# A change to a kernel

A Trainium2 kernel in Tile. Each change is traced through the code before it is run; then its result is given, and at the end why.

## The inputs

From the reference program:

~~~python
D_MODEL = 1024
BATCH = 1
SEQ = 512
DEPTH = 2
CTX_LEN = 256
GRID_W = 64
N_MIXERS = 2
N_LAYERS_A = (DEPTH + 1) // 2
N_LAYERS_B = DEPTH // 2
BRANCH_WIDTH = D_MODEL
DA_HEAD_DIM = 64
DA_HEADS = BRANCH_WIDTH // (2 * DA_HEAD_DIM)
DA_QK_WIDTH = DA_HEADS * 2 * DA_HEAD_DIM
DA_IN_WIDTH = 2 * DA_QK_WIDTH + 2 * BRANCH_WIDTH
GQ_HEAD_DIM = 128
GQ_HEADS = BRANCH_WIDTH // GQ_HEAD_DIM
GQ_KV_HEADS = 2
GQ_Q_WIDTH = GQ_HEADS * GQ_HEAD_DIM
GQ_KV_WIDTH = GQ_KV_HEADS * GQ_HEAD_DIM
GQ_IN_WIDTH = GQ_Q_WIDTH + 2 * GQ_KV_WIDTH + BRANCH_WIDTH
ROPE_THETA = 10000.0
Q_BLOCK = 128
NORM_EPS = 1e-6
kernel_name = "hybrid_diffattn_gqa_prefix_backbone"
_drawn_inputs = setup_inputs
def setup_inputs(seed: int = 0) -> dict:
    key = jax.random.key(seed)
    ks = jax.random.split(key, 16)
    f32 = jnp.float32
    D = D_MODEL
    s_in = D ** -0.5
    return {
        "x": jax.random.normal(ks[0], (BATCH, SEQ, D), f32),
        "c": jax.random.normal(ks[1], (BATCH, D), f32),
        "ctx": jax.random.normal(ks[2], (BATCH, CTX_LEN, D), f32),
        "c_ctx": jax.random.normal(ks[3], (D,), f32),
        "ada_w": jax.random.normal(ks[4], (DEPTH, D, 3 * D), f32) * (0.5 * s_in),
        "ada_b": jax.random.normal(ks[5], (DEPTH, 3 * D), f32) * 0.01,
        "pre_g": 1.0 + 0.05 * jax.random.normal(ks[6], (DEPTH, D), f32),
        "post_g": 1.0 + 0.05 * jax.random.normal(ks[7], (DEPTH, D), f32),
        "w_out": jax.random.normal(ks[8], (DEPTH, BRANCH_WIDTH, D), f32) * (BRANCH_WIDTH ** -0.5),
        "a_w_in": jax.random.normal(ks[9], (N_LAYERS_A, D, DA_IN_WIDTH), f32) * s_in,
        "a_lambda": jax.random.normal(ks[10], (N_LAYERS_A, 4, DA_HEAD_DIM), f32) * 0.1,
        "a_subln_g": 1.0 + 0.05 * jax.random.normal(ks[11], (N_LAYERS_A, 2 * DA_HEAD_DIM), f32),
        "b_w_in": jax.random.normal(ks[12], (N_LAYERS_B, D, GQ_IN_WIDTH), f32) * s_in,
        "b_qk_g": 1.0 + 0.05 * jax.random.normal(ks[13], (N_LAYERS_B, 2, GQ_HEAD_DIM), f32),
    }
def setup_inputs(seed=0):
    import zlib
    import numpy as np
    out = dict(_drawn_inputs(seed))
    spreads = {}
    factors = {'post_g': 2.771, 'a_subln_g': 3.446, 'b_qk_g': 8.0}
    for name, (base, spread) in spreads.items():
        noise = np.random.default_rng([zlib.crc32(name.encode()), seed]).standard_normal(out[name].shape)
        drawn = base * np.exp(spread * noise) if base else spread * noise
        out[name] = __import__('jax').numpy.asarray(drawn.astype(out[name].dtype))
    for name, factor in factors.items():
        out[name] = (out[name] * factor).astype(out[name].dtype)
    return out
~~~

## The kernel

This version passes the check below. Parts that the changes do not touch are left out, as marked.

~~~python
# ... lines 1 to 10 stand in the diff
ALU = mybir.AluOpType
AX = mybir.AxisListType
PSUM = bass.MemoryType.PSUM
P = 128
D = 1024
KT = 8
S = 512
C = 256
T = 768
NT = 6
NQ = 4
# ... lines 22 to 25 left out
HOT = 500
RUN = 20000
# ... lines 28 to 30 left out
ACCN = (0, 0, 3, 3, 3, 3, 3, 3)
ACD = 5.0
FILL1 = (('z', 0), ('q', 2), ('q', 1), ('z', 2), ('z', 1), ('q', 3), ('z', 3), ('z', 4), ('z', 5), ('z', 7), ('z', 6))
# ... lines 34 to 40 stand in the diff
KVE = (0, 1, 0, 1)
KV = (('k', 0), ('k', 1), ('k', 2), ('k', 3), ('t', 4), ('v', 0), ('v', 1), ('t', 5), ('k', 4), ('c', 0), ('v', 2), ('k', 5), ('c', 1), ('g', 0), ('c', 2), ('c', 3), ('v', 3), ('g', 0), ('g', 0), ('v', 5), ('g', 0), ('c', 4), ('v', 4), ('g', 0), ('c', 5), ('g', 0), ('g', 0), ('g', 0))
# ... lines 43 to 62 left out
PRI = (-100, 0, 400, 0)
# ... lines 64 to 67 left out
EN1 = 'p'
ESW = 'v'
# ... lines 70 to 81 stand in the diff
    ada_w: bass.AP,
    ada_bT: bass.AP,
    ada_b: bass.AP,
    pre_gT: bass.AP,
    post_g: bass.AP,
    w_out: bass.AP,
    a_w: bass.AP,
    a_lam: bass.AP,
    a_sub: bass.AP,
    b_w: bass.AP,
    b_qk_g: bass.AP,
    rope_a: bass.AP,
# ... lines 94 to 109 stand in the diff
    scs = [ps1.tile([P, 2, 512], F32, tag=f"sc{i}", name=f"sc{i}", bufs=1) for i in range(2)]
    lru, held = list(range(4)), {}
    def trp():
        i = lru.pop(0)
        lru.append(i)
        return banks[i]
    def pj(n):
        i = lru.pop(0)
        o = banks[i][:, :n]
        held[id(o)] = (o, i)
        return o
    def close(o):
        lru.append(held.pop(id(o))[1])
    def sc2():
        scs.append(scs.pop(0))
# ... lines 125 to 129 left out
    def pv_mm(o, vh, vl, c, ah, al, kt, first, last):
        terms = [(v, a, e) for v, a in ((vh, ah), (vl, ah), (vh, al)) for e in range(2)]
# ... lines 132 to 138 stand in the diff
    nc.vector.tensor_copy(ones_r, ones)
    eps = con.tile([P, 1], F32, name="eps")
    nc.vector.memset(eps, EPS)
    mhalf = con.tile([P, 2], F32, name="mhalf")
    nc.vector.memset(mhalf, -0.5)
    for _ in range(NWARM):
        nc.tensor.matmul(banks[3][:, :P], ones, ones, start=True, stop=True)
    ccol = con.tile([P, 2, KT], F32, name="ccol")
    nc.sync.dma_start(ccol, c_col)
    pre = con.tile([P, 2, KT], F32, name="pre")
# ... lines 149 to 156 left out
        nc.scalar.activation(a, a, AF.Ln, bias=1.0)
# ... lines 158 to 181 left out
    def wsplit(src, eng, pool, slot, key):
        r = wp.tile([P, 1024], F32, tag="raw", name=nm("raw"), bufs=2)
        nc.sync.dma_start(r if len(src.shape) == 2 else r.rearrange("p (k n) -> p k n", k=src.shape[1]), src)
        hi, lo = w_pair(pool, slot, key)
# ... lines 186 to 194 left out
    class WStream:
        def __init__(self):
            self.items, self.ready, self.pools, self.own = [], {}, [[wp, list(range(WBUFS)), WBUFS, None]], {}
        def add(self, key, src, eng):
            self.items.append((key, src, eng))
# ... lines 200 to 204 left out
        def fill(self):
            while self.items:
                key, src, eng = self.items[0]
# ... lines 208 to 214 left out
        def get(self, key):
            return self.ready.pop(key)
# ... lines 217 to 224 left out
        def extend(self, pool, bufs, keys=None):
# ... lines 226 to 230 left out
    def add_wout(layer):
        for c, n in (OUTC, OUTC1)[layer]:
            per = 1024 // n
            for k in range(KT // per):
                src = w_out[layer, k * per * P:(k + 1) * per * P, c:c + n].rearrange("(k p) n -> p k n", p=P)
# ... lines 236 to 242 left out
    for kind, h in fill0:
        a_keys += {"qk": [(h, 0), (h, 1)], "v": [(h, 2), (h + 1, 2)], "z": [(h, 3)]}[kind]
# ... lines 245 to 249 left out
    for kind, i in [("q", 0)] + fill1:
        for g in (2 * i, 2 * i + 1) if kind == "q" else (12 + i,):
# ... lines 252 to 262 stand in the diff
    def add(gen):
        fillq.append(gen)
        return gen
    def piece():
        i = 0
        while i < min(len(fillq), AHEAD):
            try:
                cost = next(fillq[i])
            except StopIteration:
                fillq.pop(i)
# ... lines 273 to 280 left out
        while fillq and (gen is None or gen in fillq):
            ok_ = piece()
            assert ok_ or not fillq or (gen is not None and gen not in fillq)
    class Step:
        def __init__(self, f, cost, lag=(), at=0.0, ready=None, hot=True):
            self.f, self.cost, self.lag, self.at, self.ready, self.hot, self.t = f, cost, list(lag), at, ready, hot, None
        def due(self):
# ... lines 288 to 292 left out
            if self.ready is not None:
                q = self.ready()
                r = 1e9 if q is None else max(r, q)
            return r
    def flow(layer, streams):
        streams = [list(q) for q in streams]
        while any(streams):
            due, i = min((q[0].due(), i) for i, q in enumerate(streams) if q)
            if due > clock[0] and piece():
                continue
            assert due < 1e8
# ... lines 304 to 310 stand in the diff
            clock[0] += step.cost
            step.t = clock[0]
    def chunk(layer, tstep, mstep, kts, after, ts, ms):
        for i, kt in enumerate(kts):
            t = Step(lambda kt=kt: tstep(kt), 0.44, [(s_, LA[layer]) for s_ in after])
            if i:
                t.lag.append((ts[-1], LT[layer]))
            if len(ms) >= AB:
                t.lag.append((ms[-AB], 0.0))
            m = Step(lambda kt=kt: mstep(kt), 0.65, [(t, LM[layer])])
# ... lines 321 to 324 left out
    def colsum(o, src, parts):
        hi, lo = parts
        nc.scalar.copy(hi, src)
        nc.gpsimd.tensor_tensor(lo, src, f32(hi), ALU.subtract)
        nc.tensor.matmul(o, ones_r, hi, start=True, stop=False)
        nc.tensor.matmul(o, ones_r, lo, start=False, stop=True)
# ... lines 331 to 343 left out
    def run(gen):
        for _ in gen:
            pass
    def out_proj(o, ghi, glo, w, m, n, lo=0, hi=KT):
# ... lines 348 to 361 left out
    def mod_cols(layer, half, which, psrc):
        for v in range(2):
            src = psrc(v)
            dst = mods[:, layer, v, which, half * 4:half * 4 + 4]
            b = abT[:, layer, which, half * 4:half * 4 + 4]
            if which == 0:
                nc.vector.tensor_tensor(dst, src, b, ALU.add)
            else:
# ... lines 370 to 376 stand in the diff
    halves = ((0, 384), (384, 768))
    def proj_fm(o, w, n_lo, n_hi, k_lo=0, k_hi=KT):
        whi, wlo = w
        for kt in range(k_lo, k_hi):
# ... lines 381 to 392 stand in the diff
    sel32 = cp.tile([P, 2], F32, name="sel32", bufs=1)
    nc.vector.tensor_reduce(sel32, ident.rearrange("p (j r) -> p r j", j=4)[:, 0:2, :], AX.X, ALU.add)
    selb = [cp.tile([P, P], F32, name=f"selb{v}", bufs=1) for v in range(2)]
    for v in range(2):
        nc.vector.tensor_copy(selb[v], sel32[:, v:v + 1].to_broadcast([P, P]))
    preb = cp.tile([P, KT], F32, name="preb", bufs=1)
    nc.vector.scalar_tensor_tensor(preb, abT[:, 0, 1, :], 1.0, pre[:, 0, :], ALU.add, ALU.mult)
    def cols4(o, g, ts):
        prev = None
        for j in (3, 2, 1, 0):
            with after(prev):
                prev = nc.tensor.matmul(
# ... lines 405 to 445 left out
    def raw_tile():
        return wp.tile([P, 1024], F32, tag="raw", name=nm("raw"), bufs=2)
# ... lines 448 to 464 left out
        for j, (hi, lo) in enumerate((wq, wk0)):
# ... lines 466 to 468 left out
    def v_split(half, rv):
        hi, lo = wv0[half]
# ... lines 471 to 490 left out
    def x_tile(t):
# ... lines 492 to 496 left out
        pt = [sc2()] if t < NQ else [trp(), trp()]
        for kt in range(KT):
            o = pt[0][:, kt // 4, :] if t < NQ else pt[kt // 4]
            nc.tensor.transpose(o[:, (kt % 4) * P:(kt % 4 + 1) * P], xs[t][:, kt * P:(kt + 1) * P], ident)
        for j in range(2):
            src = (pt[0][:, j] if t < NQ else pt[j]).rearrange("p (k n) -> p k n", k=4)
            dst = xnt[:, 4 * j:4 * j + 4, t * P:(t + 1) * P]
            if XE[t] >> j & 1:
                nc.scalar.copy(dst, src)
            else:
# ... lines 507 to 513 stand in the diff
        if v == 0:
            hhi[kt], hlo[kt] = htile(), htile()
        a, b = ((0, 512), (512, 768))[v]
        hf = st.tile([P, 512], F32, tag="hf", name=nm("hf"), bufs=2)[:, :b - a]
        s_, h_ = mods[:, 0, v, 1, kt:kt + 1], mods[:, 0, v, 0, kt:kt + 1]
        if EHF[v][kt] == "a":
            nc.scalar.activation(hf, xnt[:, kt, a:b], AF.Identity, scale=s_, bias=h_)
        else:
            VP[EHF[v][kt]].tensor_scalar(hf, xnt[:, kt, a:b], s_, h_, ALU.mult, ALU.add)
        nc.scalar.activation(hhi[kt][:, a:b], xnt[:, kt, a:b], AF.Identity, scale=s_, bias=h_)
# ... lines 524 to 577 left out
    for pr in range(NQT):
        kts = (2 * pr, 2 * pr + 1)
        if pr + 1 < NQT:
# ... lines 581 to 607 left out
            if pr:
                run(v_part(kts, (2, 3)))
            run(qk_part(kts, 1))
            run(v_part(kts, (4, 5)))
        else:
            for i in range(2):
                for j in range(2):
                    run(qk_part(kts, j, (i,)))
# ... lines 616 to 622 stand in the diff
        def grp_load(i):
            if i < len(groups):
                layer, sec, g = groups[i]
                t = loaded[i] = t0.tile([P, 4, 512], F32, tag="araw", name=nm("araw"), bufs=1)
                nc.sync.dma_start(
                    t, ada_w[layer, g * 512:(g + 1) * 512, sec * 512:(sec + 1) * 512].rearrange("(k p) n -> p k n", p=P))
        def grp_mm(i):
            layer, sec, g = groups[i]
            t = loaded.pop(i)
            o = trp()
            prev = None
            for j in range(4):
                with after(prev):
                    prev = nc.tensor.matmul(o[32 * j:32 * j + 32, :], s32[:, 4 * g + j, :], t[:, j, :], start=True, stop=True)
# ... lines 637 to 643 left out
        def ada1_finish(layer, sec):
            r = rows.pop((layer, sec))
# ... lines 646 to 649 left out
            mod_cols(layer, sec % 2, sec // 2, lambda v: ov_[:, v, :])
        qk, pend, qk_t = {}, {}, {}
        vt = {}
# ... lines 653 to 662 stand in the diff
            if a == 0:
                sw = t0.tile([P, 512], F32, tag="tmp", name=nm("sw"), bufs=3)
                for j in range(2):
                    nc.scalar.dma_start(sw[j:P:2, :], r[1 - j:P:2, :512])
                eng.tensor_tensor(r[:, :512], r[:, :512], rope[:, 0, :], ALU.mult)
                VP[ESW].tensor_tensor(sw, sw, rope[:, 1, :], ALU.mult)
                eng.tensor_tensor(r[:, :512], r[:, :512], sw, ALU.add)
        def qk_split_(h, rr, eng=nc.gpsimd):
            qk[h] = tuple(t0.tile([P, T], F32R, tag=f"qk{i}", name=nm("qk"), bufs=1) for i in range(4))
            for r, hi, lo in ((rr[0], *qk[h][:2]), (rr[1], *qk[h][2:])):
                nc.scalar.copy(hi, r)
                eng.tensor_tensor(lo, r, f32(hi), ALU.subtract)
        def qr_tile():
            return t0.tile([P, T], F32, tag="qr", name=nm("qr"), bufs=4)
# ... lines 677 to 741 left out
        def s_units(h, qts):
            res = []
            def unit(qt):
                k0, nk = (0, T) if qt < NQ else (512, C)
                l, ps_ = small(2), []
                if nk == T:
                    sc = [sc2(), sc2()]
                else:
                    if h < KT - 1 or qt == NQ:
                        sts["sc"] = sc2()
                    sc = [sts["sc"]] * 2
# ... lines 753 to 755 left out
                prev = None
                for j in range(nk // w):
                    c = slice(k0 + j * w, k0 + j * w + w)
                    for i, (a, b) in enumerate(((qh, kh_), (qh, kl_), (ql, kh_))):
                        for m in (1, 0):
                            r = slice(m * 64, m * 64 + 64)
                            with after(prev), chained(prev):
                                prev = nc.tensor.matmul(
                                    sc[m][:, j if nk == T else m, :w], a[r, tok], b[r, c], start=i == 0, stop=i == 2)
                for m in range(2):
# ... lines 766 to 772 stand in the diff
                    r = l[:, m:m + 1]
                    nc.vector.reciprocal(r, r)
                    if m == 0:
                        scaled(EP0, pt, pt, r)
                    else:
                        nc.vector.tensor_tensor(r, r, nlam, ALU.mult)
                        nc.vector.scalar_tensor_tensor(ps_[0], pt, r, ps_[0], ALU.mult, ALU.add)
                        res.append(ps_[0])
            def unit_ctx():
                sc = [sc2(), sc2()]
                qh, ql, kh_, kl_ = qk[h]
                prev = None
                for qt in (NQ, NQ + 1):
                    tok = slice(qt * P, (qt + 1) * P)
                    for i, (a, b) in enumerate(((qh, kh_), (qh, kl_), (ql, kh_))):
                        for m in (1, 0):
                            r = slice(m * 64, m * 64 + 64)
                            with after(prev), chained(prev):
                                prev = nc.tensor.matmul(
                                    sc[m][:, qt - NQ, :C], a[r, tok], b[r, S:T], start=i == 0, stop=i == 2)
                l = [small(2), small(2)]
                pts = []
# ... lines 795 to 801 stand in the diff
                    nc.vector.reciprocal(l[m], l[m])
                    if m:
# ... lines 804 to 813 left out
            cost = 1.2 if qts[0] < NQ else 0.5
            return res, [Step(lambda qt=qt: unit(qt), cost) for qt in qts]
        def pv_steps(h, at, ch, after, ts, ms):
            kts = range(6) if ch < 2 else range(4, 6)
            st = {}
            def tstep(kt):
# ... lines 820 to 824 left out
                if h == 0 and ch == 0 and kt == 0:
                    t0.tile([P, 8], F32, name="pad_a")
# ... lines 827 to 876 left out
            r = wp.tile([P, 1024], F32, tag="raw", name=nm("raw"), bufs=2)
# ... lines 878 to 880 left out
        hp.tile([P, 8], F32, name="pad_h", bufs=1)
# ... lines 882 to 914 left out
        for kind, i in fill0:
# ... lines 916 to 929 left out
        def wrap(step, before=None, after=None):
# ... lines 931 to 938 left out
        def out_early():
# ... lines 940 to 945 left out
            for ms in ((0, 1), (2, 3), (4, 5)):
                while ms[0] == 2 and KT - 1 not in sdone:
                    yield None
                if ms[0] < NQ:
                    sc = sc2()
# ... lines 951 to 960 left out
        for h in range(KT):
            per = ATT + DL0[h] + sum(7.7 if f[0] == 'z' else 15.4 for f in HF0[h] if f != ('qk', 1))
            span = per - GAP0
            lo, hi = sum(ACCN[:h]), sum(ACCN[:h + 1])
            for i in range(lo, min(hi, len(A_))):
                A_[i].at = at_ + per * (i - lo + 0.5) / (hi - lo)
            for ch in range(3):
                at, u = s_units(h, (2 * ch, 2 * ch + 1))
# ... lines 969 to 995 left out
            else:
                for a, b, i in ((0, 512, -2), (512, 768, -1)):
                    X_.append(Step(lambda a=a, b=b: subln_last(a, b), 0.9, [(M_[i], 2.5)], ready=lambda: clock[0] if len(ghi) >= KT - 1 else None))
            at_ += per
        for st_ in A_[sum(ACCN):]:
            st_.at = at_
        add(out_early())
        flow(0, [S_, T_, M_, X_, A_])
# ... lines 1004 to 1010 stand in the diff
        sl = slice(t * P, (t + 1) * P)
        for kt in range(KT):
# ... lines 1013 to 1015 left out
            yield 3 * 256 / 2400.0
    x1 = [h1p.tile([P, D], F32, name=f"x1_{t}", bufs=1) for t in range(NQ)]
    gate1 = h1p.tile([P, D], F32, name="gate1")
    order = (0, 1, 2, 3, 4, 5)
# ... lines 1020 to 1026 stand in the diff
    gacc = h1p.tile([P, D], F32, name="gacc")
    for m, t in ((0, gate1), (1, gacc)):
        nc.sync.dma_start(t, xc[m * P:(m + 1) * P, :])
    gloads = []
    def gate1_load(i):
        half, k2 = divmod(i, 4)
        gw = bp.tile([P, 1024], F32, tag="gw", name=nm("gw"), bufs=2)
        nc.sync.dma_start(
            gw.rearrange("p (k n) -> p k n", k=2),
            ada_w[1, k2 * 256:(k2 + 1) * 256, 2 * D + half * 512:2 * D + half * 512 + 512].rearrange("(k p) n -> p k n", p=P),
# ... lines 1037 to 1054 left out
        nc.scalar.activation(jk, src, AF.Square, scale=D ** -0.5, accum_out=dst)
# ... lines 1056 to 1100 left out
    def h1_tr(m, j):
# ... lines 1102 to 1108 left out
        for k in range(4):
            kt = j * 4 + k
            src, s_, h_ = tr[:, k * P:(k + 1) * P], mods[:, 1, v, 1, kt:kt + 1], mods[:, 1, v, 0, kt:kt + 1]
# ... lines 1112 to 1118 left out
    for i, m in enumerate(order):
        o = pj(n)
        run(out_proj(o, ghi, glo, w, m, n, 0, 4))
        if i >= 2:
            h1_tr(order[i - 2], 0)
        run(out_proj(o, ghi, glo, w, m, n, 4, 8))
        resid_a(m, o)
        if i >= 2:
            h1_tr(order[i - 2], 1)
# ... lines 1128 to 1134 stand in the diff
        gq = t1p.tile([P, 2, P], F32, name="gq")
        nc.scalar.dma_start(gq, b_qk_g.partition_broadcast(P))
        cosb = ropeb[:, 0, :].rearrange("p (t d) -> p t d", t=4)
        sinb = ropeb[:, 1, :].rearrange("p (t d) -> p t d", t=4)
        kh = t1p.tile([P, 2, T], F32R, name="kh")
        kl = t1p.tile([P, 2, T], F32R, name="kl")
        t1p.tile([P, 8], F32, name="pad_v")
        vh = t1p.tile([P, NT, 256], F32R, name="vh")
        vl = t1p.tile([P, NT, 256], F32R, name="vl")
        def rope_tok(dst, src, t):
# ... lines 1145 to 1164 left out
        late, ktr = [], []
        for i in range(2):
            gate1_load(i)
        def k_tr(m, kr):
            tr = trp()
            for j in range(2):
                nc.tensor.transpose(tr[:, j * P:(j + 1) * P], kr[:, j * P:(j + 1) * P], ident)
            tv = tr[:, :256].rearrange("p (j n) -> p j n", j=2)
            sl = slice(m * P, (m + 1) * P)
# ... lines 1174 to 1186 stand in the diff
            ktr.append((m, kr))
        wv = None
        for what, m in KV:
# ... lines 1190 to 1192 left out
            elif what == "c":
                k_tr(*ktr.pop(0))
            elif what == "g":
                gate1_acc()
            else:
# ... lines 1198 to 1200 left out
                run(proj_tok(o, wk if what == "k" else wv, m))
                if late:
                    k_rope(*late.pop())
                if what == "k":
                    late.append((m, o, head_rstd(o)))
                else:
                    nc.scalar.copy(vh[:, m, :], o)
                    nc.vector.tensor_tensor(vl[:, m, :], o, f32(vh[:, m, :]), ALU.subtract)
# ... lines 1209 to 1215 stand in the diff
        for j in range(2):
            nc.gpsimd.tensor_tensor(
# ... lines 1218 to 1220 left out
        def q_proj(p):
            while not ws.has(2 * p, 2 * p + 1):
                yield None
            w = (ws.get(2 * p), ws.get(2 * p + 1))
            qr = []
            for m in range(NQ):
                o = pj(256)
# ... lines 1228 to 1234 stand in the diff
            ws.release(2 * p, 2 * p + 1)
            qlate[p] = qr
            q_t[p] = clock[0]
        qlate, q_t = {}, {}
        def q_tr(p, j):
            qr = qlate[p]
            tr = trp()
            for m in range(NQ):
                nc.tensor.transpose(tr[:, m * P:(m + 1) * P], qr[m][:, j * P:(j + 1) * P], ident)
# ... lines 1244 to 1268 left out
        def s1_units(h, ms):
            res = []
            def unit(m):
# ... lines 1272 to 1274 left out
                sc = sc2()
# ... lines 1276 to 1284 left out
                pt = t1q.tile([P, T], F32, tag="p", name=nm("p"), bufs=5)
# ... lines 1286 to 1291 left out
        def pv1_steps(h, at, ch, after, ts, ms):
            g = h // 4
            st = {}
            def tstep(kt):
# ... lines 1296 to 1299 left out
                if h == 0 and ch == 0 and kt == 0:
                    t1q.tile([P, 8], F32, name="pad_b")
# ... lines 1302 to 1324 left out
        t1p.tile([P, 8], F32, name="pad_t")
# ... lines 1326 to 1329 left out
            b = wp.tile([P, 1024], F32, tag="raw", name=nm("raw"), bufs=2)
# ... lines 1331 to 1348 left out
        for kind, i in fill1:
# ... lines 1350 to 1444 left out
def kernel(**inputs):
# ... lines 1446 to 1488 left out
    nc = bacc.Bacc("TRN2", target_bir_lowering=False, num_devices=1, dynamic_dma_scratch_size=2048)
    args = [
        nc.dram_tensor(f"in_{k}", a.shape, mybir.dt.from_np(a.dtype), kind="ExternalInput").ap()
# ... lines 1492 to 1498 stand in the diff
~~~

## The check

Each version is built for the chip and then run in the instruction-level simulator with its race detector on. The run must end, and the outputs must be finite and agree with the reference within bounds. A version can fail by a data race, a semaphore race, a deadlock, NaN or inf, wrong values, a read of memory that it has not written, or a refusal by the build. The simulator fills memory that was never written with NaN and refuses most reads of bytes that still belong to an earlier tile. Tile gives a tile its slot at its first write; tiles of one tag take their slots in the order in which the code first writes them, while other ready work may be reordered; a deadlock over slots is found when the kernel is built. The race detector takes semaphore waits and drains, with what follows from them, as order. Queue order serves between TensorE's matmuls and transposes, except in the row-tile case below; on another engine it does not order a compute instruction's write after an earlier compute instruction's read, whatever the distance. It also counts as data races, when nothing orders them, two engines on one PSUM bank and 32-partition quadrant, reads included; two matmuls from different row tiles of one tiling mode into one bank and quadrant; and two Pool instructions in which different Q7 cores both read or both write the same 16 partitions, the cores being counted from each operand's start partition. A wait on an engine's compute instruction covers its earlier compute instructions. Most reads of SBUF or PSUM bytes last written under another tensor's name are refused, padding included.

## Change 1, to the kernel above

~~~diff
--- before.py
+++ after.py
@@ -1,10 +1,9 @@
 import math
-from contextlib import ExitStack, nullcontext
+from contextlib import ExitStack, contextmanager, nullcontext
 import concourse.bass as bass
 import concourse.tile as tile
 from concourse import mybir
 from concourse._compat import with_exitstack
-from concourse.masks import make_identity
 F32 = mybir.dt.float32
 F32R = mybir.dt.float32r
 AF = mybir.ActivationFunctionType
@@ -34,7 +33,7 @@
 HOT0 = (4200, 3100, 0, 4800)
 HOT1 = (1100, 2900, 2600, 2600, 2100)
 WARM = 5400
-AGB = 11
+AGB = 14
 PRE = 14.0
 TS = 9.0
 HFD = 2
@@ -70,12 +69,366 @@
 EG1 = 'a'
 LM = (4.5, 4.5)
 AB = 3
+MEM = 227168
+AHEAD_OPS = 1500
+SLOT = {}
 def f32(ap):
     return ap.bitcast(F32)
+class Op:
+    __slots__ = ("n", "eng", "meth", "args", "kw", "prio", "kind", "cost", "outs", "ins", "preds", "soft", "succ", "left", "head", "next", "ready", "start", "end")
+QUEUE = {"tensor": "PE", "scalar": "ACT", "vector": "DVE", "gpsimd": "POOL", "sync": "SP"}
+SELF = {"PE": 0, "ACT": 90, "DVE": 105, "POOL": 82, "SP": 60, "MARK": 0}
+HAND = {
+    ("ACT", "DVE"): 32, ("DVE", "ACT"): 34, ("PE", "DVE"): 38, ("PE", "ACT"): 37, ("POOL", "DVE"): 35, ("POOL", "ACT"): 34,
+    ("ACT", "POOL"): 81, ("DVE", "POOL"): 90, ("PE", "POOL"): 60, ("DMA", "ACT"): 23, ("DMA", "DVE"): 60, ("DMA", "POOL"): 150,
+    ("DMA", "PE"): 43, ("ACT", "PE"): 53, ("DVE", "PE"): 55, ("POOL", "PE"): 50,
+}
+ISSUE = {"ACT": 108, "DVE": 82, "POOL": 36}
+MMS = {128: 109, 256: 118, 384: 175, 512: 231}
+def free_size(ap):
+    n = 1
+    for d in ap.shape[1:]:
+        n *= d
+    return n
+class Plan:
+    def __init__(self, mem, psum, sizes):
+        self.mem, self.sizes = mem, sizes
+        self.psum = dict(psum)
+        self.banks = {t.tensor.name: t.free_size() for t in psum.values()}
+        self.width = mem.shape[1]
+        self.ops, self.offs, self.tail, self.seen = [], [0], None, {}
+        self.marks = []
+        self.pools, self.stack = [], {"left": [], "right": []}
+        for q in QUEUE:
+            setattr(self, q, Queue(self.add, QUEUE[q]))
+    def pool(self, name, side="left", psum=False):
+        return Pool(self, name, side, psum)
+    @contextmanager
+    def priority(self, off):
+        self.offs.append(self.offs[-1] + off)
+        yield
+        self.offs.pop()
+    @contextmanager
+    def behind(self, op):
+        self.tail = op
+        yield
+        self.tail = None
+    def places(self, ap):
+        size = 2 if ap.dtype == mybir.dt.bfloat16 else 4
+        dims = ap.ap
+        name = ap.tensor.name
+        width = self.banks[name] if name in self.banks else self.width * 4 // size
+        p0, c0 = divmod(ap.offset, width)
+        step = max(1, dims[0][0] // width)
+        parts = 0
+        for i in range(dims[0][1]):
+            p = p0 + i * step
+            parts |= 1 << (p // 32 * 2 + p % 2)
+        ext, far = 1, []
+        for s, c in sorted((s, c) for s, c in dims[1:] if c > 1 and s > 0):
+            if s <= ext:
+                ext += s * (c - 1)
+            else:
+                far.append((s, c))
+        at = [c0]
+        for s, c in far:
+            if len(at) * c <= 16:
+                at = [a + s * k for a in at for k in range(c)]
+            else:
+                ext += s * (c - 1)
+        return name, [(a * size, (a + ext) * size) for a in at], parts
+    def pages(self, name, lo, hi):
+        return (0,) if name in self.banks else range(lo // 2048, (hi - 1) // 2048 + 1)
+    def add(self, q, meth, args, kw):
+        op = Op()
+        op.n, op.eng, op.meth, op.args, op.kw = len(self.ops), q, meth, args, kw
+        op.prio = op.n - self.offs[-1]
+        op.next, op.head = None, op
+        self.ops.append(op)
+        if self.sizes is None:
+            return op
+        aps = [a for a in args if isinstance(a, bass.AP)]
+        outs, ins = aps[:1], aps[1:]
+        for k, v in kw.items():
+            if isinstance(v, bass.AP):
+                (outs if k in ("out", "accum_out") else ins).append(v)
+        op.preds, op.soft = set(), set()
+        fresh = []
+        for aps_, w in ((ins, 0), (outs, 1)):
+            for ap in aps_:
+                if ap.space == bass.MemoryType.DRAM:
+                    continue
+                name, spans, parts = self.places(ap)
+                if name not in self.banks:
+                    at = spans[0][0]
+                    p = next(p for p in self.pools if p.open and p.base <= at < p.base + p.size)
+                    p.users.add(op)
+                    if p.mark is not None:
+                        op.preds.add(p.mark)
+                    held = p.held[max(lo for lo in p.held if lo <= at)]
+                    ring = held[0]
+                    held[2].add(op)
+                    op.preds |= held[3]
+                    if held[1] is None:
+                        held[1] = len(ring)
+                        ring.append(op)
+                    if held[1] and ring[held[1] - 1] is not op:
+                        op.soft.add(ring[held[1] - 1])
+                if w and q == "PE":
+                    spans = [(0, self.banks[name] * 4)]
+                for lo, hi in spans:
+                    for pg in self.pages(name, lo, hi):
+                        keep = []
+                        for h in self.seen.get((name, pg), ()):
+                            hop, hlo, hhi, hp, hw = h
+                            meet = hlo < hi and lo < hhi and hp & parts
+                            if hop is not op and ((w or hw) and meet or name in self.banks and hop.eng != q):
+                                op.preds.add(hop)
+                            if meet and w and (lo <= hlo and hi >= hhi or name not in self.banks and lo <= max(hlo, pg * 2048) and hi >= min(hhi, pg * 2048 + 2048)) and not hp & ~parts:
+                                continue
+                            keep.append(h)
+                        self.seen[name, pg] = keep
+                    fresh.append((name, lo, hi, parts, w))
+        for name, lo, hi, parts, w in fresh:
+            for pg in self.pages(name, lo, hi):
+                self.seen.setdefault((name, pg), []).append((op, lo, hi, parts, w))
+        self.price(op, outs, ins)
+        if self.tail is not None:
+            op.head = self.tail.head
+            self.tail.next = op
+            op.soft.add(self.tail)
+            op.head.preds |= {p for p in op.preds if p.head is not op.head}
+            op.head.soft |= {p for p in op.soft if p.head is not op.head}
+        return op
+    def bound(self, users):
+        if not users:
+            return None
+        op = Op()
+        op.n, op.eng, op.prio, op.kind, op.next, op.cost = len(self.ops), "MARK", 0, None, None, 0
+        op.head, op.preds, op.soft = op, users, set()
+        self.marks.append(op)
+        return op
+    def price(self, op, outs, ins):
+        q, n = op.eng, free_size(outs[0])
+        big = max([n] + [free_size(a) for a in ins])
+        ps = [a.tensor.name in self.banks for a in ins]
+        op.kind = None
+        if op.meth == "dma_start":
+            op.kind, k = "D", 4
+            for d in outs[0].shape:
+                k *= d
+            op.cost = k
+        elif q == "PE":
+            if op.meth == "transpose":
+                op.kind, op.cost = "T", 109
+            elif outs[0].shape[0] == 32:
+                op.kind, op.cost = "A", 436 if n == 512 else 240
+            elif ins[0].shape[0] == 64:
+                op.kind, op.cost = "S", MMS.get(n, 0.45 * n)
+            else:
+                op.kind = "M"
+                op.cost = MMS.get(n, 0.45 * n) if ins[0].dtype == F32R else 131 if n <= 8 else 430 if n == 128 else 1.68 * n
+        elif q == "ACT":
+            func = op.args[2] if op.meth == "activation" else None
+            op.cost = 164 + 0.824 * n if any(ps[:1]) else 195 + 0.833 * n
+            if "accum_out" in op.kw:
+                op.cost += 100
+            if func == AF.Identity:
+                op.cost += 190
+            elif isinstance(op.kw.get("bias"), bass.AP):
+                op.cost += 100
+        elif q == "DVE":
+            if op.meth == "memset":
+                op.cost = 60 + 0.82 * n
+            elif op.meth in ("tensor_scalar", "tensor_copy") and not any(ps) and big > 8:
+                op.cost = 260 + 0.48 * n
+            elif op.meth == "scalar_tensor_tensor" and big > 8:
+                op.cost = 180 + 1.0 * n
+            else:
+                op.cost = 155 + 1.04 * big
+        else:
+            if op.meth == "memset":
+                op.cost = 100 + 0.82 * n
+            elif op.meth == "tensor_scalar":
+                op.cost = 190 if n <= 8 else 260 + 0.845 * n
+            elif n <= 8:
+                op.cost = (560 if n == 1 else 690) if op.args[-1] == ALU.pow else 190
+            else:
+                op.cost = 190 + 2.155 * n
+        if q in ("DVE", "POOL") and op.kind is None and op.meth not in ("reciprocal", "tensor_reduce", "memset"):
+            if not any(ps) and outs[0].tensor.name not in self.banks:
+                op.kind = 0.75 if n <= 8 else 0.5 if sum(free_size(a) > 8 for a in ins) >= 2 else 0.25
+    def schedule(self, rank):
+        ops, count = self.ops + self.marks, len(self.ops)
+        for op in ops:
+            op.succ, op.ready, op.start = [], 0.0, None
+        for op in ops:
+            op.left = len(op.preds | op.soft)
+            for p in op.preds | op.soft:
+                p.succ.append(op)
+        cand = {e: set() for e in SELF}
+        for op in ops:
+            if op.left == 0:
+                cand[op.eng].add(op)
+        free = dict.fromkeys(SELF, 0.0)
+        hold = {"DVE": 0.0, "POOL": 0.0}
+        dma, must, last, run, order, land = 0.0, None, None, 0, [], [0.0] * 8
+        low = 0
+        while len(order) < count:
+            best = None
+            while low < count and ops[low].start is not None:
+                low += 1
+            for e, c in cand.items():
+                c = [o for o in c if o.n < low + AHEAD_OPS]
+                if not c:
+                    continue
+                if e == "PE" and must is not None:
+                    if must not in c:
+                        continue
+                    op = must
+                else:
+                    f = free[e]
+                    m = min(max(o.ready, f) for o in c)
+                    op = min((o for o in c if max(o.ready, f) <= m), key=rank)
+                s = max(op.ready, free[e])
+                if best is None or s < best[0]:
+                    best = s, op
+            s, op = best
+            e = src = op.eng
+            cand[e].discard(op)
+            if e == "MARK":
+                end = s
+            else:
+                order.append(op)
+            if e == "MARK":
+                pass
+            elif op.kind == "D":
+                s = max(s, land.pop(0))
+                go = s + (330 if e == "SP" else 450)
+                dma = max(dma, go + 300) + op.cost / 350.0
+                end = max(go + 1700 + op.cost / 350.0, dma)
+                land.append(end)
+                src, free[e] = "DMA", go
+            elif e == "PE":
+                k, pen = op.kind, 0
+                if last is not None and k != last and k in "SA":
+                    pen = 92
+                st = max(op.ready, free[e] + pen)
+                late = op.ready > free[e] + pen + 40
+                run = run + 1 if k == last and k in "SA" else 0
+                if k == "S":
+                    gap = 3 if run % 2 == 0 else op.cost - 3 + (106 if run == 1 else 0)
+                elif k == "A":
+                    gap = 7 if run % 4 != 3 else op.cost * 2 + 39
+                else:
+                    gap = op.cost + (60 if late else 57 if last in ("S", "A") else 0)
+                if last == "S" and k != "S" and st == free[e]:
+                    st += 94
+                end = st + (op.cost * 2 + 150 if k == "A" else 165 + max(118, op.cost) + (60 if k == "S" else 0))
+                free[e] = st + gap
+                last, s, must = k, st, op.next
+            else:
+                d = op.cost
+                if e in hold and op.kind is not None:
+                    d += op.kind * min(1800, max(0.0, hold["POOL" if e == "DVE" else "DVE"] - s))
+                    hold[e] = s + d
+                end = s + d
+                free[e] = end - ISSUE[e]
+            op.start, op.end = s, end
+            for o in op.succ:
+                if op in o.preds:
+                    if e == "MARK":
+                        t = end
+                    elif o.eng == "MARK":
+                        t = end + 40
+                    elif src == o.eng:
+                        t = s if src == "PE" else end + SELF[src]
+                    else:
+                        t = end + HAND.get((src, o.eng), 50)
+                    o.ready = max(o.ready, t)
+                elif o.eng != e:
+                    o.ready = max(o.ready, s + 5)
+                o.left -= 1
+                if o.left == 0:
+                    cand[o.eng].add(o)
+        return order
+class Emit:
+    def __init__(self, tc):
+        self.tc, self.ops = tc, []
+        for q in QUEUE:
+            setattr(self, q, Queue(self.add, getattr(tc.nc, q)))
+    def add(self, eng, meth, args, kw):
+        self.ops.append(getattr(eng, meth)(*args, **kw))
+        return self.ops[-1]
+    def pool(self, name, side="left", psum=False):
+        space = {"space": PSUM} if psum else {"side": side, "reuse_waits": "tile"}
+        return self.tc.tile_pool(name=name, bufs=1, **space)
+    def priority(self, off):
+        return nullcontext()
+    def behind(self, op):
+        return nullcontext()
+    def chain(self, order):
+        info, last = mybir.DependencyInfo(mybir.DependencyClass.NoSync, mybir.DependencyReason.DATA), {}
+        for op in order:
+            ins = self.ops[op.n].ins
+            if op.eng in last:
+                self.tc.add_manual_dep(ins, last[op.eng].name, info, reason="plan")
+            last[op.eng] = ins
+class Queue:
+    def __init__(self, add, eng):
+        self.add, self.eng = add, eng
+    def __getattr__(self, meth):
+        return lambda *args, **kw: self.add(self.eng, meth, args, kw)
+class Pool:
+    def __init__(self, plan, name, side, psum):
+        self.plan, self.name, self.side, self.psum = plan, name, side, psum
+    def place(self, size):
+        self.used += size
+        return self.base + self.used - size if self.plan.sizes else 0
+    def tile(self, shape, dtype, tag=None, name=None, bufs=1):
+        if self.psum:
+            return self.plan.psum[name]
+        n = 2 if dtype == mybir.dt.bfloat16 else 4
+        free = 1
+        for d in shape[1:]:
+            free *= d
+        size = -(-free * n // 32) * 32
+        slots, turn, ring = self.tags.setdefault(tag or name, ([], [0], []))
+        if len(slots) < bufs:
+            slots.append((self.place(SLOT.get((self.name, tag), size)), size))
+        lo = slots[turn[0] % bufs][0]
+        turn[0] += 1
+        self.held[lo] = [ring, None, set(), self.held[lo][2] if lo in self.held else set()]
+        ap = self.plan.mem[: shape[0], lo // 4 : lo // 4 + size // 4]
+        if dtype != F32:
+            ap = ap.bitcast(dtype)
+        ap = ap[:, :free]
+        if len(shape) > 2:
+            letters = "abcd"[: len(shape) - 1]
+            ap = ap.rearrange(f"p ({' '.join(letters)}) -> p {' '.join(letters)}", **{x: d for x, d in zip(letters[1:], shape[2:])})
+        return ap
+    def __enter__(self):
+        plan = self.plan
+        st = plan.stack[self.side]
+        self.size = plan.sizes.get(self.name, 0) if plan.sizes else 0
+        below = sum(p.size for p in st)
+        self.base = below if self.side == "left" else plan.width * 4 - below - self.size
+        self.used, self.tags, self.held = 0, {}, {}
+        if not self.psum:
+            st.append(self)
+            plan.pools.append(self)
+            self.open, self.users, self.mark = True, set(), None
+            if plan.sizes:
+                self.mark = plan.bound({o for p in plan.pools if not p.open for o in p.users if p.base < self.base + self.size and self.base < p.base + p.size})
+        return self
+    def __exit__(self, *exc):
+        if not self.psum:
+            self.open = False
+            self.plan.stack[self.side].remove(self)
 @with_exitstack
 def tile_backbone(
     ctx: ExitStack,
-    tc: tile.TileContext,
+    pl,
     x: bass.AP,
     xc: bass.AP,
     c_col: bass.AP,
@@ -94,16 +447,15 @@
     rope_b: bass.AP,
     out: bass.AP,
 ):
-    nc = tc.nc
+    nc = pl
     uid = [0]
     def nm(s):
         uid[0] += 1
         return f"{s}_{uid[0]}"
-    nc.scalar.preload_act_table_set("natural_log_exp_and_others")
-    con = ctx.enter_context(tc.tile_pool(name="con", bufs=1))
-    wp = ctx.enter_context(tc.tile_pool(name="wp", bufs=4))
-    sm = ctx.enter_context(tc.tile_pool(name="sm", bufs=6))
-    ps1 = ctx.enter_context(tc.tile_pool(name="ps1", bufs=1, space=PSUM))
+    con = ctx.enter_context(pl.pool("con"))
+    wp = ctx.enter_context(pl.pool("wp"))
+    sm = ctx.enter_context(pl.pool("sm"))
+    ps1 = ctx.enter_context(pl.pool("ps1", psum=True))
     def small(n=1):
         return sm.tile([P, 8], F32, tag="sm", name=nm("sm"), bufs=24)[:, :n]
     banks = [ps1.tile([P, 512], F32, tag=f"bk{i}", name=f"bk{i}", bufs=1) for i in range(4)]
@@ -132,7 +484,9 @@
         for i, (v, a, e) in enumerate(terms):
             nc.tensor.matmul(o, v[:, kt + e, c], a[:, e * 256:e * 256 + 256], start=first and i == 0, stop=last and i == 5)
     ident = con.tile([P, P], F32, name="ident")
-    make_identity(nc, ident)
+    nc.gpsimd.memset(ident, 0.0)
+    nc.gpsimd.affine_select(
+        out=ident, in_=ident, compare_op=ALU.not_equal, fill=1.0, base=0, pattern=[[-1, P]], channel_multiplier=1)
     ones = con.tile([P, P], F32, name="ones")
     nc.vector.memset(ones, 1.0)
     ones_r = con.tile([P, P], F32R, name="ones_r")
@@ -252,11 +606,11 @@
             ws.add(g, b_w[g], nc.gpsimd)
     add_wout(1)
     def after(prev):
-        return nullcontext() if prev is None else tc.issue_after(prev.ins)
+        return nullcontext() if prev is None else pl.behind(prev)
     def chained(prev):
-        return nullcontext() if prev is None else tc.high_priority(offset=RUN)
+        return nullcontext() if prev is None else pl.priority(RUN)
     def hot(f, *args):
-        with tc.high_priority(offset=HOT):
+        with pl.priority(HOT):
             f(*args)
     fillq = []
     clock = [0.0]
@@ -304,7 +658,7 @@
             step = streams[i].pop(0)
             clock[0] = max(clock[0], due)
             if step.hot:
-                with tc.high_priority(offset=(HOT0, HOT1)[layer][i]):
+                with pl.priority((HOT0, HOT1)[layer][i]):
                     step.f()
             else:
                 step.f()
@@ -370,7 +724,7 @@
                 nc.vector.scalar_tensor_tensor(dst, src, 1.0, b, ALU.add, ALU.add)
                 nc.vector.tensor_tensor(dst, dst, pre[:, layer, half * 4:half * 4 + 4], ALU.mult)
     pool_h = ExitStack()
-    hp = pool_h.enter_context(tc.tile_pool(name="hp", bufs=16, side="right"))
+    hp = pool_h.enter_context(pl.pool("hp", "right"))
     def htile():
         return hp.tile([P, T], F32R, tag="h", name=nm("h"), bufs=16)
     hhi, hlo = [None] * KT, [None] * KT
@@ -381,12 +735,12 @@
             mm3(o, gcols(whi, kt), gcols(wlo, kt), hhi[kt][:, n_lo:n_hi], hlo[kt][:, n_lo:n_hi], kt == 0, kt == KT - 1)
             yield 3 * (n_hi - n_lo) / 2400.0
     st_pool = ExitStack()
-    st = st_pool.enter_context(tc.tile_pool(name="st", bufs=1))
+    st = st_pool.enter_context(pl.pool("st"))
     xnt = st.tile([P, KT, T], F32, name="xnt")
     NQT = 4
     scv = scol.rearrange("p v k -> p k v")
     pool_c = ExitStack()
-    cp = pool_c.enter_context(tc.tile_pool(name="cp", bufs=1, side="right"))
+    cp = pool_c.enter_context(pl.pool("cp", "right"))
     s32 = cp.tile([P, KT, 32], F32, name="s32", bufs=1)
     nc.vector.memset(s32, 0.0)
     nc.vector.tensor_copy(s32[:, :, 0:2], scv)
@@ -507,7 +861,7 @@
                 nc.vector.tensor_copy(dst, src)
     def pri(f, i):
         def g(*args):
-            with tc.high_priority(offset=PRI[i]):
+            with pl.priority(PRI[i]):
                 f(*args)
         return g
     def ht(kt, v):
@@ -616,7 +970,7 @@
     ws.release((0, 0), (0, 1), retract=True)
     st_pool.close()
     gT = [None] * KT
-    with tc.tile_pool(name="t0", bufs=1) as t0:
+    with pl.pool("t0") as t0:
         SECS = ((0, 4), (0, 5), (1, 0), (1, 2), (1, 1), (1, 3))
         groups = [(layer, sec, g) for layer, sec in SECS for g in range(2)]
         loaded, rows = {}, {}
@@ -653,10 +1007,10 @@
         szt = {}
         done, sdone, pvdone = set(), {-1}, {-1}
         def qk_evac(*args):
-            with tc.high_priority(offset=WARM):
+            with pl.priority(WARM):
                 qk_evac_(*args)
         def qk_split(*args):
-            with tc.high_priority(offset=WARM):
+            with pl.priority(WARM):
                 qk_split_(*args)
         def qk_evac_(which, r, o, a, b, eng=nc.gpsimd):
             nc.scalar.activation(r[:, a:b], o, AF.Copy, scale=SC_A if which == 0 else 1.0)
@@ -766,7 +1120,7 @@
                     scv = sc[m][:, :, :384] if nk == T else sc[m][:, m, :256]
                     mx = small()
                     nc.vector.tensor_reduce(mx, scv, AX.XY if nk == T else AX.X, ALU.max, negate=True)
-                    pt = t0.tile([P, T], F32, tag=f"p{m}", name=nm("p"), bufs=4 if m == 0 else 2)[:, :nk]
+                    pt = t0.tile([P, T], F32, tag=f"p{m}", name=nm("p"), bufs=6 if m == 0 else 2)[:, :nk]
                     pv_ = pt.rearrange("p (j n) -> p j n", j=2) if nk == T else pt
                     nc.scalar.activation(pv_, scv, AF.Exp, bias=mx, accum_out=l[:, m:m + 1])
                     ps_.append(pt)
@@ -795,7 +1149,7 @@
                 for m in range(2):
                     mx = small(2)
                     nc.vector.tensor_reduce(mx, sc[m][:, :, :C], AX.X, ALU.max, negate=True)
-                    pt = t0.tile([P, T], F32, tag=f"p{m}", name=nm("p"), bufs=4 if m == 0 else 2)
+                    pt = t0.tile([P, T], F32, tag=f"p{m}", name=nm("p"), bufs=6 if m == 0 else 2)
                     pts.append([pt[:, e * C:(e + 1) * C] for e in range(2)])
                     for e in range(2):
                         nc.scalar.activation(pts[m][e], sc[m][:, e, :C], AF.Exp, bias=mx[:, e:e + 1], accum_out=l[m][:, e:e + 1])
@@ -1004,7 +1358,7 @@
         drain()
         w_o = w_o[0]
     pool_c.close()
-    h1p = ctx.enter_context(tc.tile_pool(name="h1p", bufs=1))
+    h1p = ctx.enter_context(pl.pool("h1p"))
     def htile1(n):
         return h1p.tile([P, KT, n], F32R, tag="h1", name=nm("h1"), bufs=2)
     def proj_tok(o, w, t):
@@ -1020,7 +1374,7 @@
     h1hi, h1lo = htile1(T), htile1(T)
     BF = mybir.dt.bfloat16
     bp_stack = ExitStack()
-    bp = bp_stack.enter_context(tc.tile_pool(name="bp", bufs=1))
+    bp = bp_stack.enter_context(pl.pool("bp"))
     ws.extend(bp, WX[0], [*wout_keys(0, *OUTC[1]), *wout_keys(0, *OUTC[2]), 8, 9, 10, 11])
     for m in range(NQ):
         nc.sync.dma_start(x1[m], x[m * P:(m + 1) * P, :])
@@ -1128,7 +1482,7 @@
         resid_b(m)
     ws.release(*wout_keys(0, c, n))
     pool_h.close()
-    with tc.tile_pool(name="t1", bufs=1, side="right") as t1p:
+    with pl.pool("t1", "right") as t1p:
         gT1 = [None] * KT
         ropeb = con.tile([P, 2, 512], F32, tag="rope", name="ropeb")
         nc.scalar.dma_start(ropeb, rope_b)
@@ -1174,13 +1528,13 @@
             nc.scalar.copy(kh[:, :, sl], tv)
             nc.vector.tensor_tensor(kl[:, :, sl], tv, f32(kh[:, :, sl]), ALU.subtract)
         def k_rope(m, o, r):
-            kn = t1p.tile([P, 256], F32, tag="qt", name=nm("kn"), bufs=9)
+            kn = t1p.tile([P, 256], F32, tag="qt", name=nm("kn"), bufs=10)
             for j in range(2):
                 sl = slice(j * P, (j + 1) * P)
                 nc.vector.scalar_tensor_tensor(kn[:, sl], o[:, sl], r[:, j:j + 1], gq[:, 1, :], ALU.mult, ALU.mult)
             close(o)
             if m < NQ:
-                kr = t1p.tile([P, 256], F32, tag="qt", name=nm("kr"), bufs=9)
+                kr = t1p.tile([P, 256], F32, tag="qt", name=nm("kr"), bufs=10)
                 rope_tok(kr, kn, m)
             else:
                 kr = kn
@@ -1209,7 +1563,7 @@
                     close(o)
         ws.release(8, 9, 10, 11, retract=True)
         bp_stack.close()
-        t1q = ctx.enter_context(tc.tile_pool(name="t1q", bufs=1))
+        t1q = ctx.enter_context(pl.pool("t1q"))
         ws.extend(t1q, WX[1])
         gqv = gq[:, 0, :].unsqueeze(1)
         nc.gpsimd.tensor_tensor(cosb, cosb, gqv.to_broadcast([P, 4, P]), ALU.mult)
@@ -1228,7 +1582,7 @@
                 yield from proj_tok(o, w, m)
                 qrs[p, m] = head_rstd(o)
                 nc.vector.tensor_scalar(qrs[p, m], qrs[p, m], SC_B, None, ALU.mult)
-                q = t1p.tile([P, 256], F32, tag="qt", name=nm("q"), bufs=9)
+                q = t1p.tile([P, 256], F32, tag="qt", name=nm("q"), bufs=10)
                 rope_tok(q, o, m)
                 close(o)
                 qr.append(q)
@@ -1492,7 +1846,20 @@
         for k, a in arrays.items()
     ]
     args.append(nc.dram_tensor("out_x", (S, D), F32, kind="ExternalOutput").ap())
+    with tile.TileContext(bacc.Bacc("TRN2", target_bir_lowering=False, num_devices=1, dynamic_dma_scratch_size=2048)) as tc:
+        with tc.tile_pool(name="mem", bufs=1) as mp, tc.tile_pool(name="ps1", bufs=1, space=PSUM) as ps1:
+            psum = {f"bk{i}": ps1.tile([P, 512], F32, name=f"bk{i}")[:] for i in range(4)}
+            psum |= {f"sc{i}": ps1.tile([P, 2, 512], F32, name=f"sc{i}")[:] for i in range(2)}
+            mem = mp.tile([P, MEM // 4], F32, name="mem")[:]
+            sizes, pl = None, None
+            while pl is None or sizes != pl.sizes:
+                pl = Plan(mem, psum, sizes)
+                tile_backbone(pl, *args)
+                sizes = {p.name: p.used for p in pl.pools}
     with tile.TileContext(nc, schedule_with_timeline_sim=True) as tc:
-        tile_backbone(tc, *args)
+        nc.scalar.preload_act_table_set("natural_log_exp_and_others")
+        em = Emit(tc)
+        tile_backbone(em, *args)
+        em.chain(pl.schedule(lambda o: o.prio))
     r = run_bass_kernel_spmd(nc, [{f"in_{k}": a for k, a in arrays.items()}], core_ids=[0])
     return r.results[0]["out_x"].reshape(1, S, D)
~~~

### Trace

1. The diff, hunk by hunk:
 - Imports: `contextmanager` comes in and `make_identity` goes out.
 - `AGB` goes from 11 to 14. It is a buffer count whose use is not printed.
 - New block: `MEM`, `AHEAD_OPS`, `SLOT`, and the classes `Op`, `Plan`, `Emit`, `Queue` and `Pool`.
 - `tile_backbone` takes `pl`, sets `nc = pl`, and opens con, wp, sm and ps1 through `pl.pool(...)`.
 - `ident` is built by a GpSimd `memset` and an `affine_select`.
 - `after`, `chained`, `hot`, `flow`, `pri`, `qk_evac` and `qk_split` use `pl.behind` and `pl.priority`.
 - Pools hp, st, cp, t0, h1p, bp, t1 and t1q go through `pl.pool`. hp, cp and t1 are on the right side.
 - Tag `p0` goes from 4 to 6 buffers. Tag `qt` goes from 9 to 10 in three places.
 - `kernel` runs planning passes on a throwaway context, then an `Emit` pass, then `em.chain(...)`.

2. Identity. `nc.gpsimd.memset(ident, 0.0)` writes all 128 by 128 elements. `affine_select` then keeps the input where p - j is not 0 and fills 1.0 where it is 0, which gives an identity. Both instructions start at partition 0, so each Q7 core reads only the partitions that it wrote itself. The operands are in SBUF, which GpSimd may access. Every byte is written before the first transpose reads `ident`.

3. Slot counts. `p0` holds `[P, T]` fp32, which is 768*4 = 3072 bytes, so two more slots add 6144 bytes. `qt` holds `[P, 256]` fp32, so one more slot adds 1024 bytes. All three printed `qt` uses carry 10, and both printed `p0` uses carry 6. The tile that `AGB` counts is not printed, and neither are `WBUFS` and `WX`, so the total cannot be formed.

4. The planning memory. `MEM` is 227168 bytes per partition. The active 224 KiB is 229376 bytes, and less the 2048 bytes of DMA scratch it is 227328. That leaves at most 160 bytes. 227168/32 = 7099 exactly, so padding adds nothing. The four `bk` tiles take one bank each and the two `sc` tiles two each, 8 banks in all. The throwaway context has room for both.

5. Does the fixed point over sizes end? On the first pass `sizes` is None, `place` returns 0, and `used` still accumulates. On the second pass `plan.sizes` is a dict and `used` grows by the same amounts. The new dict then equals `pl.sizes` and the loop `while pl is None or sizes != pl.sizes` stops. This arithmetic holds provided that a pass over `tile_backbone` completes.

6. What does the first pass execute? `pl = Plan(mem, psum, None)`, then `tile_backbone(pl, *args)`. Inside, `nc = pl`, and the first pool line is `con = ctx.enter_context(pl.pool("con"))`. `Plan.pool` returns `Pool(self, name, side, psum)`. `ExitStack.enter_context` calls `Pool.__enter__` and hands back that method's return value, so `con` is whatever `__enter__` returns.

7. `Pool.__enter__`, line by line: it sets `plan`, `st`, `self.size`, `below`, `self.base`, and then `self.used, self.tags, self.held = 0, {}, {}`. Under `if not self.psum` it appends to the stack and the pool list and sets `self.open, self.users, self.mark`. Under `if plan.sizes` it sets `self.mark`. No `return self` was found on either branch, so the method likely returns None.

8. Could another line supply the object? `Pool` has only `place`, `tile`, `__enter__` and `__exit__`, with no base class and no decorator. `Plan.pool` is a plain method, unlike `priority` and `behind`, which carry `@contextmanager`. `ctx` comes from `with_exitstack` and is annotated `ExitStack`, whose `enter_context` passes the result through. Nothing rebinds `con`, `wp`, `sm` or `ps1` between the opening and the printed uses.

9. First use. After the four pools and `def small`, the line `banks = [ps1.tile([P, 512], ...) for i in range(4)]` runs with `ps1` None. The attribute `tile` does not exist on None, so Python raises at i = 0. Later uses such as `con.tile([P, P], F32, name="ident")`, `hp.tile` and `with pl.pool("t0") as t0` would meet the same None. The planning loop comes before the real `TileContext(nc, ...)`, so no instruction of the kernel is built.

10. The remaining places, had the pass gone on. In `Emit`, `priority` and `behind` are `nullcontext()`, so the order within a row-tile group rests on `chain`. `chain` gives every instruction a NoSync edge to the previous one on its queue, in planned order. In `schedule`, `must = op.next` keeps chained matmuls adjacent, and `op.head.preds |=` moves their inputs ahead of the group. The printed chained loops issue only matmuls between head and tail, so no cycle arises there.

11. Slot deadlock under the chain. `held[3]` carries the earlier users of a slot into `op.preds`, and `ring` makes first writes follow in order through `op.soft`. `mark` makes a new pool wait for the users of closed pools whose ranges overlap it. The planned order therefore respects slot reuse within the planner's own layout. Whether the real allocator with `"reuse_waits": "tile"` agrees is not settled by the printed lines.

12. Data hazards. `DependencyClass.NoSync` edges only order issue. The `Emit` pass still writes to ordinary pool tiles, so Tile tracks its data dependencies and generates its waits. No semaphore is written by hand and no printed wait is removed.

13. Weighing. The space total and the agreement between plan and allocator are possible troubles at a later stage. The missing return value is certain on every schedule and is met first, in the first planning pass, before any instruction reaches the simulator. The forecast is that the build stops with an attribute error on None at `ps1.tile`, which counts as the build not accepting the kernel. The main doubt is whether the printed `__enter__` is complete.

Verdict before the run: the build refuses it (chance of passing: 23 in 100).

### Result

The version passed the check.

## Why change 1 passed

A near version deadlocked:

~~~text
DeadlockException: Deadlock detected!
Tile raw_159_1196 (needed by I-1197, InstDMACopy from kernel.py::355) is waiting for a slot of tag 'raw' of pool 'wp' (bufs=2); all of that tag's slots are held by raw_112_883, raw_128_1002.
If the tiles on a line above must be live at the same time, raise bufs= for their tag or give some of them another tag.
  line 1853, in kernel: with tile.TileContext(nc, schedule_with_timeline_sim=True) as tc:
~~~

From that version to this one (the hunks that bear on the fault; 2 others are left out):

~~~diff
--- before.py
+++ after.py
@@ -166,4 +166,13 @@
                     if p.mark is not None:
                         op.preds.add(p.mark)
+                    held = p.held[max(lo for lo in p.held if lo <= at)]
+                    ring = held[0]
+                    held[2].add(op)
+                    op.preds |= held[3]
+                    if held[1] is None:
+                        held[1] = len(ring)
+                        ring.append(op)
+                    if held[1] and ring[held[1] - 1] is not op:
+                        op.soft.add(ring[held[1] - 1])
                 if w and q == "PE":
                     spans = [(0, self.banks[name] * 4)]
@@ -184,10 +193,4 @@
             for pg in self.pages(name, lo, hi):
                 self.seen.setdefault((name, pg), []).append((op, lo, hi, parts, w))
-        if meth == "dma_start" and outs[0].space != bass.MemoryType.DRAM:
-            at = self.places(outs[0])[1][0][0]
-            tag = next(t for lo, hi, t in reversed(self.made) if lo <= at < hi)
-            if tag in self.loads and self.loads[tag].eng == q:
-                op.soft.add(self.loads[tag])
-            self.loads[tag] = op
         self.price(op, outs, ins)
         if self.tail is not None:
@@ -196,4 +199,5 @@
             op.soft.add(self.tail)
             op.head.preds |= {p for p in op.preds if p.head is not op.head}
+            op.head.soft |= {p for p in op.soft if p.head is not op.head}
         return op
     def bound(self, users):
@@ -388,10 +394,10 @@
             free *= d
         size = -(-free * n // 32) * 32
-        slots, turn = self.tags.setdefault(tag or name, ([], [0]))
+        slots, turn, ring = self.tags.setdefault(tag or name, ([], [0], []))
         if len(slots) < bufs:
             slots.append((self.place(SLOT.get((self.name, tag), size)), size))
         lo = slots[turn[0] % bufs][0]
         turn[0] += 1
-        self.plan.made.append((lo, lo + size, (self.name, tag or name)))
+        self.held[lo] = [ring, None, set(), self.held[lo][2] if lo in self.held else set()]
         ap = self.plan.mem[: shape[0], lo // 4 : lo // 4 + size // 4]
         if dtype != F32:
@@ -408,5 +414,5 @@
         below = sum(p.size for p in st)
         self.base = below if self.side == "left" else plan.width * 4 - below - self.size
-        self.used, self.tags = 0, {}
+        self.used, self.tags, self.held = 0, {}, {}
         if not self.psum:
             st.append(self)
~~~

The riskiest part is `chain`: every instruction gets a NoSync edge to its predecessor on its queue. A planned order that ignores slot turnover can therefore place an instruction ahead of the one that frees its slot.

The near version ended this way. `raw_159_1196` waited for tag `raw` (`bufs=2`), both slots being held by `raw_112_883` and `raw_128_1002`. Its soft edge covered only `dma_start` loads of a tag on the same queue (`self.loads[tag].eng == q`). Otherwise, within a pool, it knew reuse only through overlapping bytes in `seen`.

The passing version records each slot's occupant. `op.preds |= held[3]` puts a tile's accesses behind the recorded users of the slot's previous tile. `op.soft.add(ring[held[1] - 1])` keeps first writes of a tag in code order across queues, and `op.head.soft |= ...` lifts that order to the head of a matmul group.

The rule, stated under the check, is that a tag's slots are given at first write, in the order written. The message shows the wait and its holders. Which queued instruction closed the cycle is not named; likely a reader of a held `raw` tile sat behind work needing `raw_159_1196`. Which of the new edges alone would suffice was not run.

On a chip. No chip run of this version is shown, and a pass in the simulator leaves that open.

The trace in hindsight. Steps 7 to 9 went wrong. They overlooked the `return self` that stands before `def __exit__(self, *exc):` in the printed `__enter__`, and called an attribute error certain. Step 13 even named the completeness of the printed `__enter__` as the main doubt, without testing it. The hunk headers test it: `@@ -70,12 +69,366` announces 366 new lines, and 366 are printed, `return self` included. The near diff's header `+414,5` places `below = ...` where the printed lines put it. The run shows that the pools did reach their users.

Step 8 also left `__init__` out of its list of the methods of `Pool`. Step 11 quoted `held[3]` and `ring`, the lines that matter, and rightly concluded that the planned order respects slot reuse in the planner's layout. It left only the agreement with the real allocator at "not settled". Step 10 named `op.head.preds |=` and omitted `op.head.soft |=`, which lifts the first-write order to the head of a group. Its claim that no cycle arises rested only on the matmul loops. The arithmetic of steps 3 and 4 (6144 and 1024 bytes, at most 160 bytes left, 8 banks) stands.

To carry over. When a change fixes every queue's order from a plan, check that the plan carries slot reuse and each tag's first-write order across all queues, grouped instructions included. Before calling a missing line a certain fault, read the hunk's printed lines again and compare their count with its header.
